# A change to a kernel

A Trainium2 kernel in raw Bass. Each change is traced through the code before it is run; then its result is given, and at the end why.

## The inputs

From the reference program:

~~~python
D_MODEL = 1024
BATCH = 1
SEQ = 256
DEPTH = 2
HEAD_DIM = 64
BLOCK = 128
A_Q_HEADS = 8
A_KV_HEADS = 2
A_WINDOW = 128
B_Q_HEADS = 8
B_KV_HEADS = 2
CMP_LEN = 32
CMP_STRIDE = 16
CMP_HIDDEN = 128
SLC_LEN = 64
N_SLC = 16
N_LOCAL_SLC = 2
B_WINDOW = 512
D_FF = 2816
CONV_WIDTH = 3
ROPE_THETA = 10000.0
EPS = 1e-6
TINY = 1e-30
A_WIDTH = A_Q_HEADS * HEAD_DIM
A_KV_WIDTH = A_KV_HEADS * HEAD_DIM
B_WIDTH = B_Q_HEADS * HEAD_DIM
B_KV_WIDTH = B_KV_HEADS * HEAD_DIM
N_NSA_GATES = 3 * B_Q_HEADS
IN_SIZES = (A_WIDTH, A_KV_WIDTH, A_KV_WIDTH,
            B_WIDTH, B_KV_WIDTH, B_KV_WIDTH, B_KV_WIDTH, B_KV_WIDTH, B_KV_WIDTH, B_KV_WIDTH,
            N_NSA_GATES, D_MODEL, D_MODEL)
IN_COLS = sum(IN_SIZES)
MIX_WIDTH = D_MODEL
ATTN_HEADS = 8
ATTN_HEAD_DIM = 64
ATTN_DIM = ATTN_HEADS * ATTN_HEAD_DIM
CONV_DIM = D_MODEL // 4
POOL_WINDOWS = (2, 4, 8, 16)
N_POOL_GROUPS = len(POOL_WINDOWS)
POOL_DIM = D_MODEL // 4
POOL_GD = POOL_DIM // N_POOL_GROUPS
Q_BLOCK = 128
def setup_inputs(seed=0):
    out = dict(first_inputs(seed))
    for name, value in second_inputs(seed + 1).items():
        if name != "x":
            out[name + "_2"] = value
    return out
def setup_inputs(seed=0):
    import zlib
    import numpy as np
    out = dict(_drawn_inputs(seed))
    spreads = {}
    factors = {'cmp_b1': 4.194, 'ffn_conv_b': 3.927, 'pool_scale_2': 4.378}
    for name, (base, spread) in spreads.items():
        noise = np.random.default_rng([zlib.crc32(name.encode()), seed]).standard_normal(out[name].shape)
        drawn = base * np.exp(spread * noise) if base else spread * noise
        out[name] = __import__('jax').numpy.asarray(drawn.astype(out[name].dtype))
    for name, factor in factors.items():
        out[name] = (out[name] * factor).astype(out[name].dtype)
    return out
~~~

## The kernel

This version passes the check below. Parts that the changes do not touch are left out, as marked.

~~~python
from contextlib import ExitStack
import numpy as np
import concourse.bass as bass
from concourse import mybir
F32 = mybir.dt.float32
F32R = mybir.dt.float32r
I32 = mybir.dt.int32
ALU = mybir.AluOpType
ACT = mybir.ActivationFunctionType
AX_X = mybir.AxisListType.X
ds = bass.ds
P = 128
S = 256
D = 1024
KD = D // P
DEPTH = 2
FF = 2816
KF = FF // P
HD = 64
EPS = 1e-6
TINY = 1e-30
NEG = -1e30
SCALE = HD ** -0.5
GATE_COL = 2048
GA_COL = GATE_COL + 24
N_CMP = 15
RING, RAW = 4, 3
CH = 2048
# ... lines 29 to 42 left out
def host_constants():
    c = np.zeros((P, CONST_COLS), np.float32)
    def put(name, a):
        at, w = CONST_AT[name]
# ... lines 47 to 61 left out
    put("count", 1.0 / np.minimum(np.arange(1, 17)[None, None, :], width[:, :, None]))
    put("width", 1.0 / width)
# ... lines 64 to 72 stand in the diff
        self.size, self.free = [], []
        self.one = [self.first_block() for _ in range(DEPTH)]
        self.two = [self.second_block() for _ in range(DEPTH)]
    def wide(self, tiles, size=CH):
        c, t = self.chunks, self.tiles
        self.chunks, self.tiles = c + 1, t + tiles
        self.size.append(size)
        self.free.append(("sum", self.tiles))
        return c, t
    def token_major(self, groups, skew):
        n, c0, base = len(groups), self.chunks, self.passes
        def done(i, th):
            return base + i + 1 + (skew if th and i >= n - skew else 0)
        for i, (_, ks) in enumerate(groups):
# ... lines 87 to 96 left out
        return self.token_major([(dh, list(range(x, y))) for dh in range(2) for x, y in zip(cuts, cuts[1:])], 3)
    def out(self):
# ... lines 99 to 106 stand in the diff
        return p
    def second_block(self):
        p = {"up": [self.up()], "down": [self.down()]}
        p["in"] = [self.wide(2) for _ in range(10)]
# ... lines 111 to 114 left out
PLAN = Plan()
QA, KA, KS, KW, VW, QB, KCB, VCB, VA, VS = 0, 4, 5, 6, 7, 8, 12, 13, 14, 15
PLACE = [QA, QA + 1, QA + 2, QA + 3, KA, VA, QB, QB + 1, QB + 2, QB + 3, KCB, VCB, KS, VS, KW, VW]
ROPE = [0, 1, 2, 3, 4, 6, 7, 8, 9, 12, 14]
VALS = [5, 13, 15]
KEYS = [(4, KA), (12, KS), (14, KW)]
UNITS = [(g, qb, hs) for g in range(2) for qb, hs in
         ((0, [4 * g + r for r in range(4)]), (1, [4 * g, 4 * g + 1]), (1, [4 * g + 2, 4 * g + 3]))]
MAPS = [(u, 0) for u in range(6)] + [(u, b) for u in range(6) for b in (1, 2)]
LAST_MAP = list(range(6)) + [7 + 2 * u for u in range(6)]
def build(nc, a, out):
    ctx = ExitStack()
    top = [(nc.sbuf_base + 31) // 32 * 32]
    def sb(name, shape, dt=F32, at=None):
        size = (int(np.prod(shape[1:])) * 4 + 31) // 32 * 32
        if at is None:
            at = top[0]
            top[0] += size
        return nc.alloc_sbuf_tensor_at(name, list(shape), dt, offset=at), at, at + size
    raw = sb("raw", [P, RAW, CH])[0]
    whi = [sb(f"whi{n}", [P, CH], F32R)[0] for n in range(RING)]
    wlo = [sb(f"wlo{n}", [P, CH], F32R)[0] for n in range(RING)]
    hsA = sb("hsA", [P, KD, 2 * S], F32R)[0]
    hsB, hsB_at, hsB_end = sb("hsB", [P, KD, 2 * S], F32R)
    hid, ws_at, ws_end = sb("hid", [P, KF, 2 * S], F32R)
    X = sb("X", [P, 2, D])[0]
    G1 = sb("G1", [P, D])[0]
# ... lines 142 to 148 stand in the diff
    const = sb("const", [P, CONST_COLS])[0]
    nones = sb("nones", [P, P])[0]
    col = sb("col", [P, 2])[0]
# ... lines 152 to 172 stand in the diff
    HB, _, hb_end = sb("HB", [P, 2, S], at=cb_end)
    assert hb_end <= hsB_end
    w = [ws_at]
    def ws(name, shape, dt=F32):
        h, _, w[0] = sb(name, shape, dt, at=w[0])
        assert w[0] <= ws_end, (name, w[0], ws_end)
        return h
# ... lines 180 to 188 stand in the diff
    w[0] = ws_at
    SG = ws("SG", [P, 4, S])
    TA = ws("TA", [P, 4, S])
    MX = ws("MX", [P, 2, S])
# ... lines 193 to 196 left out
    SPA = ws("SPA", [P, 2, 384])
    SPB = ws("SPB", [P, 2, 384])
# ... lines 199 to 208 left out
    PCT = U1[0:16, 8:16, :].rearrange("p (n j) t -> p n (j t)", n=4)
    bank = [ctx.enter_context(nc.psum_tensor(f"bank{n}", [P, 512], F32)) for n in range(8)]
    def C(name):
        at, n = CONST_AT[name]
        return const[:, at:at + n]
    ident = C("ident")
# ... lines 215 to 224 left out
    sum_ready, low_ready, tile_out, pass_done = sem("sum_ready"), sem("low_ready"), sem("tile_out"), sem("pass_done")
# ... lines 226 to 232 left out
    cosmul_ready, rope_done, kswap_done = sem("cosmul_ready"), sem("rope_done"), sem("kswap_done")
    vt_ready, vt_out = sem("vt_ready"), sem("vt_out")
    cmp_in, cmp_hi, cmp_rhs, cmp_hid = sem("cmp_in"), sem("cmp_hi"), sem("cmp_rhs"), sem("cmp_hid")
    cmp_kv, cmp_kv_out = sem("cmp_kv"), sem("cmp_kv_out")
    cmp_z, cmp_x, cmp_e, cmp_p = sem("cmp_z"), sem("cmp_x"), sem("cmp_e"), sem("cmp_p")
    cmp_t, cmp_t_out = sem("cmp_t"), sem("cmp_t_out")
    scores_ready, nmax_ready, exp_ready, inv_ready = sem("scores_ready"), sem("nmax_ready"), sem("exp_ready"), sem("inv_ready")
    probs_ready, pt_ready, pt_out, pv_done = sem("probs_ready"), sem("pt_ready"), sem("pt_out"), sem("pv_done")
    o_hi, o_done = sem("o_hi"), sem("o_done")
# ... lines 242 to 284 left out
        return 4 * (n - 1) + (2 + 2 * th if STAGES[n - 1]["late"] else 3 + th)
    THREE = [n != 0 for n in range(LAST)]
# ... lines 287 to 303 stand in the diff
        def __init__(self, eng, s):
            self.eng, self.s, self.n = eng, s, 0
        def link(self, ins):
            self.n += 1
            ins.then_inc(self.s, 1)
            self.eng.wait_ge(self.s, self.n)
    @block.sync
    def _(sp):
# ... lines 312 to 315 left out
        def load(c, pieces):
            if c >= RAW:
                sp.wait_ge(wlo_ready, 2 * (c - RAW) + 2)
            for dst, src in pieces:
                sp.dma_start(dst, src).then_inc(landed[c % RAW], 16)
# ... lines 321 to 337 left out
        def gate(L, j, c):
            two(c, [a["w_in"][L, :, GA_COL + b * D + j * P:GA_COL + b * D + j * P + P] for b in range(2)])
# ... lines 340 to 345 left out
        at = CONST_AT["mask_cmp"][0]
        sp.dma_start(posi[:, :], a["positions"][0:1, :].broadcast_to([P, S])).then_inc(consts_in, 16)
        sp.dma_start(const[:, at:], a["const"][:, at:]).then_inc(consts_in, 16)
# ... lines 349 to 352 left out
        for L, p in enumerate(PLAN.one):
            n = 2 * L
            for s, (c, _) in enumerate(p["in"]):
                panel(c, a["w_in"][L], s * 256)
                if c == 1:
# ... lines 358 to 370 stand in the diff
                else:
                    d = raw[:, c % RAW, :].rearrange("p (b k n) -> p b k n", b=2, n=256)
                    load(c, [(d[:, b], a[nm][L, :, x * 256:x * 256 + 256].rearrange("(k p) n -> p k n", p=P))
                             for b, nm in enumerate(("w_branch_a", "w_branch_b"))])
# ... lines 375 to 380 left out
        for L, p in enumerate(PLAN.two):
# ... lines 382 to 400 left out
    def _(act):
        seq = Seq(act, act_seq)
        cut, squares = [0], [0]
        def f(out_, in_, func, **kw):
            if func == ACT.Copy:
                return nc.scalar.activation(out_, in_, func, **kw)
            kw.setdefault("bias", 0.0)
            kw.setdefault("scale", 1.0)
            return nc.scalar.activation(out_, in_, func, **kw)
        def split_to(c, part=1):
            while cut[0] < min(2 * c + part + 1, 2 * PLAN.chunks):
                c_, part_ = cut[0] // 2, cut[0] % 2
                cut[0] += 1
                if part_ == 0:
                    act.wait_ge(landed[c_ % RAW], 32 * (c_ // RAW) + 32)
                    slot_free(act, c_)
                x, y = parts(c_)[part_]
                f(whi[c_ % RING][:, x:y], raw[:, c_ % RAW, x:y], ACT.Copy).then_inc(whi_ready, 1)
        def low_copy(t, n=S, scale=1.0):
            act.wait_ge(sum_ready, t + 1)
            if t in EXTRA:
                act.wait_ge(tile_out, t - 3)
            f(low[:, t % 4, 0:n], tile_bank(t)[:, n:2 * n], ACT.Copy, scale=scale).then_inc(low_ready, 1)
# ... lines 424 to 482 left out
        for th in range(2):
            high(0, th)
            split_to(th)
        split_to(2)
        act.wait_ge(angles_ready, 2)
        f(sinT[:, :], ang[:, 3, :], ACT.Sin)
# ... lines 489 to 505 stand in the diff
                    act.wait_ge(wg_in, 16 * DEPTH)
                    f(wgs[:, :, :, 0:24], wg[:, :, :, :], ACT.Copy).then_inc(wg_hi, 1)
                if c == 4:
                    act.wait_ge(gates_part, L + 1)
                    f(GS[:, :], bank[4][0:48, :], ACT.Copy).then_inc(gates_copied, 1)
# ... lines 511 to 518 left out
                for n, (t, place) in enumerate(KEYS):
                    if t // 2 + 1 == c:
                        act.wait_ge(rope_done, 11 * L + ROPE.index(t) + 1)
                        f(KSW[HD:P, n, :], U1[0:HD, place, :], ACT.Copy)
                        f(KSW[0:HD, n, :], U1[HD:P, place, :], ACT.Copy).then_inc(kswap_done, 1)
                for n, t in enumerate(VALS):
# ... lines 525 to 557 stand in the diff
                    if m >= 2:
                        act.wait_ge(pv_done, done + m - 1)
                    f(PT[:, m % 2, :], bank[6 + m % 2][:, :], ACT.Copy).then_inc(pt_out, 1)
                if i < len(MAPS):
# ... lines 562 to 580 stand in the diff
                for m in range(2):
                    j = 2 * x + m
                    act.wait_ge(mix_ready, 8 * L + j + 1)
                    f(MS[:, j, 0:S], MX[:, m, :], ACT.Copy).then_inc(mix_hi, 1)
            for n_, (kind, x, c, t) in enumerate(p["branch"]):
# ... lines 586 to 588 left out
                if kind == "gate":
                    act.wait_ge(tile_out, t + 2)
# ... lines 591 to 597 left out
            for j, (c, t) in enumerate(p["up"]):
# ... lines 599 to 606 left out
                for n in range(2):
# ... lines 608 to 611 left out
                    f(CB[:, s, n, :], UB[:, s, n, 2:S + 2], ACT.Identity,
                      scale=convT[:, 2, k:k + 1], bias=convT[:, 3, k:k + 1]).then_inc(c0_ready, 1)
# ... lines 614 to 617 left out
        for L, p in enumerate(PLAN.two):
# ... lines 619 to 675 left out
    def _(dve):
        seq = Seq(dve, dve_seq)
        v = nc.vector
        cut = [0]
        def split_to(c, part=1):
            while cut[0] < min(2 * c + part + 1, 2 * PLAN.chunks):
                c_, part_ = cut[0] // 2, cut[0] % 2
                cut[0] += 1
                dve.wait_ge(whi_ready, cut[0])
                x, y = parts(c_)[part_]
                v.tensor_tensor(wlo[c_ % RING][:, x:y], raw[:, c_ % RAW, x:y], whi[c_ % RING][:, x:y].bitcast(F32), ALU.subtract)\
                    .then_inc(wlo_ready, 1)
        def tile_sum(t, dst, n=S, scale=1.0):
            b = t % 4
            dve.wait_ge(low_ready, t + 1)
            if scale == 1.0:
                v.tensor_tensor(dst, tile_bank(t)[:, 0:n], low[:, b, 0:n], ALU.add).then_inc(tile_out, 1)
            else:
                v.scalar_tensor_tensor(dst, tile_bank(t)[:, 0:n], scale, low[:, b, 0:n], ALU.mult, ALU.add).then_inc(tile_out, 1)
# ... lines 695 to 789 left out
        def parameters():
# ... lines 791 to 793 left out
                v.tensor_copy(convT[:, k, :], bank[5][:, (1 + k) * P:(1 + k) * P + 88])
# ... lines 795 to 805 stand in the diff
                dve.wait_ge(swap_ready, 11 * L + r + 1)
                v.tensor_tensor(tm[:, r % 2, :], bank[6 + r % 2][:, 0:S], sinT[:, :], ALU.mult).then_inc(swap_used, 1)
                dve.wait_ge(swap_used, 11 * L + r + 1)
                dve.wait_ge(cosmul_ready, 11 * L + r + 1)
                v.tensor_tensor(dst, cq[:, r % 2, :], tm[:, r % 2, :], ALU.add).then_inc(rope_done, 1)
            def cmp_build(n):
                dve.wait_ge(tile_out, t0 + 10 + n + 1)
                dst = PB[:, n, 0:480].rearrange("p (k g c) -> p k g c", g=2, c=N_CMP)
                pos = posT[:, L * 64 + n * 32:L * 64 + n * 32 + 32].rearrange("p (k e) -> p k e", e=2)
                for g in range(2):
                    src = U1[HD * g:HD * g + HD, KCB + n, :].rearrange("p (c l) -> p l c", l=16)
# ... lines 817 to 823 left out
            def cmp_lo(n):
                dve.wait_ge(cmp_hi, 2 * L + n + 1)
                v.tensor_tensor(RH[:, n, :, 30:60], PB[:, n, 0:480].rearrange("p (k c) -> p k c", c=30),
                                RH[:, n, :, 0:30].bitcast(F32), ALU.subtract).then_inc(cmp_rhs, 1)
            for c in range(12):
                split_to(in_cs[c] + 3)
                if c in (7, 8):
                    cmp_lo(c - 7)
# ... lines 832 to 843 stand in the diff
                    dve.wait_ge(wg_hi, 1)
                    v.tensor_tensor(wgs[:, :, :, 24:48], wg[:, :, :, :], wgs[:, :, :, 0:24].bitcast(F32), ALU.subtract)\
                        .then_inc(wg_split, 1)
                for r, t in enumerate(ROPE):
                    if t // 2 + 1 == c:
# ... lines 849 to 855 stand in the diff
            mask = C("mask_cmp").rearrange("p (b c) -> p b c", b=2)
            for qb in range(2):
# ... lines 858 to 861 left out
            rowsP = PC[:, :, :, 0:N_CMP].rearrange("p b h c -> p (b h) c")
            def per_row(k):
                return stc[:, k, :].unsqueeze(2).broadcast_to([P, 16, N_CMP])
# ... lines 865 to 899 stand in the diff
                if 0 <= m < len(MAPS):
# ... lines 901 to 908 stand in the diff
                        v.tensor_tensor(s_[:, 3, 0:nh], s_[:, 2, 0:nh],
                                        gate[:, 8 * qb + hs[0]:8 * qb + hs[0] + nh, br], ALU.mult).then_inc(inv_ready, 1)
                    else:
                        seq.link(v.tensor_tensor(s_[:, 1, 0:nh], s_[:, 1, 0:nh], s_[:, 2, 0:nh], ALU.add))
                        v.reciprocal(s_[:, 3, 0:nh], s_[:, 1, 0:nh]).then_inc(inv_ready, 1)
                m = i - SKEW - 2
# ... lines 915 to 924 stand in the diff
                    dve.wait_ge(mix_hi, 8 * L + j + 1)
                    v.tensor_tensor(MS[:, j, S:2 * S], MX[:, m, :], MS[:, j, 0:S].bitcast(F32), ALU.subtract).then_inc(mix_split, 1)
            for n_, (kind, x, c, t) in enumerate(p["branch"]):
# ... lines 928 to 945 left out
            def conv(j):
                y = CB[:, j % 2]
                for k in (1, 0):
                    for n in range(2):
                        at = L * 44 + j + 22 * n
# ... lines 951 to 972 left out
        for L, p in enumerate(PLAN.two):
# ... lines 974 to 1013 left out
    def _(pool):
        seq = Seq(pool, pool_seq)
        g_ = nc.gpsimd
        def product(hid0, j, other, t=None):
            if hid0 + j:
                pool.wait_ge(hid_ready, hid0 + j)
            pool.wait_ge(act_ready, hid0 + j + 1)
            if t is not None:
                pool.wait_ge(tile_out, t + 2)
            x, y = CB[:, j % 2, 0, :], other
            dst = hid[:, j, :]
            g_.tensor_tensor(HB[:, j % 2, :], x, y, ALU.mult)
            seq.link(g_.tensor_tensor(dst[:, 0:S], x, y, ALU.mult))
            g_.tensor_tensor(dst[:, S:2 * S], HB[:, j % 2, :], dst[:, 0:S].bitcast(F32), ALU.subtract).then_inc(hid_ready, 1)
# ... lines 1028 to 1048 left out
        for L, p in enumerate(PLAN.one):
            t0 = p["in"][0][1]
            for r, t in enumerate(ROPE):
                pool.wait_ge(tile_out, t0 + t + 1)
                if r >= 2:
                    pool.wait_ge(rope_done, 11 * L + r - 1)
                g_.tensor_tensor(cq[:, r % 2, :], U1[:, PLACE[t], :], cosT[:, :], ALU.mult).then_inc(cosmul_ready, 1)
            for m, (u, br) in enumerate(MAPS):
                nh = len(UNITS[u][2])
# ... lines 1058 to 1065 stand in the diff
                sg = gate_place(j)
                pool.wait_ge(sg_ready, 16 * L + 2 * j + 2)
                pool.wait_ge(tile_out, p["mix_tile"][q] + 2 * m + 2)
# ... lines 1069 to 1072 left out
                g_.tensor_tensor(MX[:, m, :], TA[:, 2 * m, :], TA[:, 2 * m + 1, :], ALU.add).then_inc(mix_ready, 1)
# ... lines 1074 to 1076 left out
        for L, p in enumerate(PLAN.two):
            def ffn(k):
                for j, (_, t) in enumerate(p["up"][k]):
                    product(KF * (DEPTH + 2 * L + k), j, UB[:, j % 2, 1, 2:S + 2], t)
                pool.wait_ge(hid_ready, KF * (DEPTH + 2 * L + k + 1))
# ... lines 1082 to 1086 left out
            for n in range(2):
                gb, y, t = U2[:, 12 + n, :], U2[:, 14 + n, :], U2[:, 16 + n, :]
                def tap(k):
                    at = CV2 + 6 * L + 2 * k + n
# ... lines 1091 to 1099 left out
            for n in range(2):
                p_ = U2[:, 18 + n, :]
# ... lines 1102 to 1112 left out
                g_.tensor_tensor(p_, d, p_, ALU.subtract).then_inc(pool_in, 1)
# ... lines 1114 to 1116 left out
    def _(pe):
        mm = nc.tensor.matmul
# ... lines 1119 to 1141 stand in the diff
            return (m * KD + k) * P
        def two_tiles(ct, at):
            c, t = ct
            chunk_here(c)
            for m in range(2):
                tile(t + m, c, [(at(m, k), hsA[:, k, :]) for k in range(KD)])
# ... lines 1148 to 1154 left out
        def enter(n, chunks, at):
            def both(k, th):
                return hsA[:, k, :].rearrange("p (x t) -> p x t", x=2)[:, :, th * P:th * P + P]
            for c, t in chunks:
                pe.wait_ge(whi_ready, 2 * c + 2)
                for dh in range(2):
                    pe.wait_ge(hs_ready, h_at(n, 0, dh))
                    for m in range(2):
                        if dh == 0 and t + m >= 4 and t + m not in EXTRA:
                            pe.wait_ge(tile_out, t + m - 3)
                        out_ = tile_bank(t + m)[:, :].rearrange("p (x t) -> p x t", x=2)[:, :, 0:P]
# ... lines 1166 to 1169 left out
            for c, t in chunks:
                chunk_here(c)
                for dh in range(2):
                    pe.wait_ge(hs_ready, h_at(n, 1, dh))
                    for m in range(2):
                        b, s = tile_bank(t + m), c % RING
                        out_ = b[:, :].rearrange("p (x t) -> p x t", x=2)[:, :, P:2 * P]
# ... lines 1177 to 1181 left out
        def token_major(n, src, waits=None, insert=None):
# ... lines 1183 to 1207 left out
            for i in range(steps - skew, steps):
                if i < steps - 1 or n == LAST:
                    products(i, 1).then_inc(pass_done, 1)
                else:
                    ks = groups[i][1]
# ... lines 1213 to 1222 left out
        pe.wait_ge(ident_in, 16)
        transposes(0, 0)
# ... lines 1225 to 1236 stand in the diff
                    for k in range(KD):
                        ins = mm(bank[4][0:48, :], wgs[:, L, k, :], hsA[:, k, :], start=k == 0, stop=k == KD - 1, **g32)
                    ins.then_inc(gates_part, 1)
                if c == 5:
                    pe.wait_ge(gates_copied, L + 1)
                    for b in range(2):
                        g_ = bank[4][:, 24 * b:24 * b + 24]
# ... lines 1244 to 1254 left out
                for t in (2 * c - 2, 2 * c - 1):
                    if t in ROPE:
                        r = ROPE.index(t)
                        pe.wait_ge(tile_out, t0 + t + 1)
# ... lines 1259 to 1262 left out
                    if t in VALS:
                        n = VALS.index(t)
                        pe.wait_ge(tile_out, t0 + t + 1)
# ... lines 1266 to 1269 left out
                        else:
                            pe.wait_ge(tile_out, t0 + 6)
# ... lines 1272 to 1283 stand in the diff
            pe.wait_ge(swap_used, 11 * L + len(ROPE))
            mm(bank[6][:, 0:30], w2cur[:, :, :].rearrange("p r d -> p (r d)"), HC[:, 0, :], start=True, stop=True, **g32)
            for g in range(2):
# ... lines 1287 to 1292 stand in the diff
                for h in range(8):
                    r, at = HD * (h % 2), (4 * qb + h // 2) * 16
# ... lines 1295 to 1316 stand in the diff
                        r = HD * (h % 2)
                        q_ = (QR if br else U1)[r:r + HD, h // 2, qb * P:qb * P + P]
# ... lines 1319 to 1335 stand in the diff
                    u, br = MAPS[m]
                    g, qb, hs = UNITS[u]
# ... lines 1338 to 1353 stand in the diff
                if kind == "gate":
                    two_tiles((c, t), in_pair)
# ... lines 1356 to 1365 left out
        for L, p in enumerate(PLAN.two):
# ... lines 1367 to 1443 left out
~~~

## The check

Each version is built for the chip and then run in the instruction-level simulator with its race detector on. The run must end, and the outputs must be finite and agree with the reference within bounds. A version can fail by a data race, a semaphore race, a deadlock, NaN or inf, wrong values, a read of memory that it has not written, or a refusal by the build. The simulator fills memory that was never written with NaN and refuses most reads of bytes that still belong to an earlier tile.

## Change 1, to the kernel above

~~~diff
--- before.py
+++ after.py
@@ -64,9 +64,10 @@
     put("freq", np.float32(10000.0) ** (-(i % 32).astype(np.float32) / np.float32(32)))
     put("sign", np.where(i % 64 < 32, -1.0, 1.0))
     return c
-EARLY = 3
-BRANCH = [("mix", 0), ("gate", 3), ("mix", 1), ("gate", 4), ("gate", 5), ("mix", 2), ("gate", 6), ("gate", 7), ("mix", 3)]
-SKEW = 3
+EARLY = 4
+BRANCH = [("mix", 0), ("gate", 4), ("mix", 1), ("gate", 5), ("mix", 2), ("gate", 6), ("gate", 7), ("mix", 3)]
+SKEW = 4
+RINGP = 5
 class Plan:
     def __init__(self):
         self.chunks, self.tiles, self.passes = 0, 0, 0
@@ -99,8 +100,11 @@
         return self.token_major([(dh, list(range(x, x + 4))) for dh in range(2) for x in (0, 4)], 3)
     def first_block(self):
         p = {"in": [self.wide(2) for _ in range(8)]}
-        early, p["cmp"] = [self.wide(2)], [self.wide(1), self.wide(1)]
-        p["early"] = early + [self.wide(2), self.wide(2)]
+        p["early"], p["cmp"] = [], []
+        for j in range(EARLY):
+            p["early"].append(self.wide(2))
+            if j < 2:
+                p["cmp"].append(self.wide(1))
         p["branch"] = [(kind, x, *self.wide(4 if kind == "mix" else 2)) for kind, x in BRANCH]
         p["mix_tile"] = [t for kind, _, _, t in p["branch"] if kind == "mix"]
         p["out"], p["up"], p["down"] = self.out(), self.up(), self.down()
@@ -142,7 +146,7 @@
     G2 = sb("G2", [P, D])[0]
     low, low_at, _ = sb("low", [P, 4, S])
     ns = sb("ns", [P, 2, 8])[0]
-    cq = sb("cq", [P, 2, S])[0]
+    cq, cq_at, _ = sb("cq", [P, 2, S])
     tm = sb("tm", [P, 2, S])[0]
     cosT = sb("cosT", [P, S])[0]
     sinT = sb("sinT", [P, S])[0]
@@ -152,21 +156,23 @@
     vecT = sb("vecT", [P, 20])[0]
     convT = sb("convT", [P, 4, 88])[0]
     posT = sb("posT", [P, P])[0]
+    V1 = sb("V1", [P, 3, 2, P])[0]
     w2all = sb("w2all", [P, DEPTH, 2, HD])[0]
     w2cur = sb("w2cur", [P, 2, HD])[0]
-    wg = sb("wg", [P, DEPTH, KD, 24])[0]
     wgs = sb("wgs", [P, DEPTH, KD, 48], F32R)[0]
     sink = sb("sink", [P, DEPTH, 8])[0]
     nsink = sb("nsink", [P, DEPTH, 8])[0]
+    sink8 = sb("sink8", [P, DEPTH, 8])[0]
     poolw = sb("poolw", [P, DEPTH, 2, P])[0]
     gates = sb("gates", [P, 2, 24])[0]
-    st = sb("st", [P, 4, 4, 4])[0]
+    st = sb("st", [P, RINGP, 4, 4])[0]
     stc = sb("stc", [P, 4, 16])[0]
     KC = sb("KC", [P, 30])[0]
-    VC = [sb(f"VC{L}", [16, 2, HD], at=low_at + 4 * S * ((PLAN.one[L]["early"][2][1] + 2) % 4))[0] for L in range(DEPTH)]
+    VC = sb("VC", [16, 2, HD], at=cq_at)[0]
     H = sb("H", [P, 2, D], at=hsB_at)[0]
     GS = sb("GS", [48, 2 * S], at=hsB_at)[0]
     RH = sb("RH", [P, 2, 16, 60], F32R, at=hsB_at + 8192)[0]
+    wg = sb("wg", [P, DEPTH, KD, 24], at=hsB_at + 8192)[0]
     HC = sb("HC", [P, 2, 30], at=hsB_at + 8192 + 7680)[0]
     UB, _, ub_end = sb("UB", [P, 2, 2, S + 2], at=hsB_at)
     CB, _, cb_end = sb("CB", [P, 2, 2, S], at=ub_end)
@@ -180,9 +186,8 @@
     U1 = ws("U1", [P, 16, S])
     QR = ws("QR", [P, 4, S])
     KSW = ws("KSW", [P, 3, S])
-    V1 = ws("V1", [P, 3, 2, P])
     rows_at = w[0]
-    PB = ws("PB", [P, 4, 512])
+    PB = ws("PB", [P, RINGP, 512])
     PC = sb("PC", [P, 2, 8, 16], at=w[0])[0]
     PT = ws("PT", [P, 2, 512])
     SGE = ws("SGE", [P, 6, S])
@@ -287,17 +292,20 @@
     EXTRA = [p["up"][2][1] for p in PLAN.one] + [p["in"][2][1] for p in PLAN.one[1:]] + [p[k][2][1] for p in PLAN.two for k in ("in",)] + \
             [p["up"][f][2][1] for p in PLAN.two for f in range(2)]
     EXTRA = {t + m: 4 + m for t in EXTRA for m in range(2)}
+    PLACED = {p["early"][3][1] + m: 2 + m for p in PLAN.one for m in range(2)}
     def tile_bank(t):
-        return bank[EXTRA.get(t, t % 4)]
+        return bank[EXTRA[t] if t in EXTRA else PLACED.get(t, t % 4)]
     def gate_place(j):
+        if j == 3:
+            return tm[:, :, :]
         return SGE[:, 2 * j:2 * j + 2, :] if j < EARLY else SG[:, 2 * (j % 2):2 * (j % 2) + 2, :]
-    def o_places(o, p):
+    def o_places(o):
         g, qb, hs = UNITS[o % 6]
-        r, j0, nj = HD * p, 4 * (o // 6) + hs[0] // 2, len(hs) // 2
-        src = bank[2 + o % 2][0:HD, 0:len(hs) * P].rearrange("d (j e q) -> d j e q", e=2, q=P)[:, :, p, :]
-        return (lambda part: hsB[r:r + HD, j0:j0 + nj, part * S + qb * P:part * S + qb * P + P]), src
+        j0, nj = 4 * (o // 6) + hs[0] // 2, len(hs) // 2
+        src = bank[2 + o % 2][:, 0:nj * P].rearrange("d (j q) -> d j q", q=P)
+        return (lambda part: hsB[:, j0:j0 + nj, part * S + qb * P:part * S + qb * P + P]), src
     def score_place(i, x, keys):
-        return bank[(0 if i % 2 else 4) + x % 2][:, x // 2 * keys:x // 2 * keys + keys]
+        return bank[(4 if i % 2 else 0) + x % 2][:, x // 2 * keys:x // 2 * keys + keys]
     def z_bank(h):
         return bank[(4, 5, 2, 3)[h % 4]]
     class Seq:
@@ -358,13 +366,13 @@
                     sp.dma_start(const[:, P:at], a["const"][:, P:at]).then_inc(masks_in, 16)
                 if s == 6:
                     gains(n + 1)
-            gate(L, 0, p["early"][0][0])
-            for k, (c, _) in enumerate(p["cmp"]):
-                v = a["cmp_w1"][L, k].rearrange("(k p) n -> p k n", p=P)
-                d = raw[:, c % RAW, :].rearrange("p (k n) -> p k n", n=P)
-                load(c, [(d[:, x:x + 8], v[:, x:x + 8]) for x in (0, 8)])
-            for j in range(1, EARLY):
+            for j in range(EARLY):
                 gate(L, j, p["early"][j][0])
+                if j < 2:
+                    c = p["cmp"][j][0]
+                    v = a["cmp_w1"][L, j].rearrange("(k p) n -> p k n", p=P)
+                    d = raw[:, c % RAW, :].rearrange("p (k n) -> p k n", n=P)
+                    load(c, [(d[:, x:x + 8], v[:, x:x + 8]) for x in (0, 8)])
             for kind, x, c, _ in p["branch"]:
                 if kind == "gate":
                     gate(L, x, c)
@@ -489,17 +497,17 @@
         f(cosT[:, :], ang[:, 4, :], ACT.Sin).then_inc(tables_ready, 1)
         for L, p in enumerate(PLAN.one):
             n0, t0 = 2 * L, p["in"][0][1]
-            in_cs = [c for c, _ in p["in"]] + [p["early"][0][0]] + [c for c, _ in p["cmp"]] + [p["early"][1][0]]
+            in_cs = [c for c, _ in p["in"]] + [p[k][n][0] for n in range(2) for k in ("early", "cmp")]
             for c in range(12):
                 split_to(in_cs[c] + 3)
                 if c in (7, 8):
                     n = c - 7
                     act.wait_ge(cmp_in, 2 * L + n + 1)
                     f(RH[:, n, :, 0:30], PB[:, n, 0:480].rearrange("p (k c) -> p k c", c=30), ACT.Copy).then_inc(cmp_hi, 1)
-                if c in (9, 10):
-                    low_copy(p["cmp"][c - 9][1], n=30)
+                if c in (9, 11):
+                    low_copy(p["cmp"][c // 2 - 4][1], n=30)
                 else:
-                    t = p["early"][1][1] if c == 11 else t0 + 2 * c
+                    t = p["early"][c // 2 - 4][1] if c > 7 else t0 + 2 * c
                     low_copy(t)
                     low_copy(t + 1)
                 if c == 3 and L == 0:
@@ -525,33 +533,37 @@
                     if t // 2 + 1 == c:
                         act.wait_ge(vt_ready, 3 * L + n + 1)
                         f(V1[:, n, :, :], bank[5][:, 0:S].rearrange("p (b k) -> p b k", k=P), ACT.Copy).then_inc(vt_out, 1)
-                if c in (9, 10):
-                    n = c - 9
+                if c in (9, 11):
+                    n = c // 2 - 4
                     act.wait_ge(tile_out, p["cmp"][n][1] + 1)
                     f(HC[:, n, :], HC[:, n, :], ACT.Gelu_apprx_tanh,
                       bias=vecT[:, B1 + 2 * L + n:B1 + 2 * L + n + 1]).then_inc(cmp_hid, 1)
+            third, fourth = p["early"][2][1], p["early"][3][1]
+            low_copy(third)
             act.wait_ge(cmp_kv, L + 1)
-            act.wait_ge(tile_out, p["early"][1][1] + 2)
+            act.wait_ge(rope_done, 11 * L + len(ROPE))
             f(KC[:, :], bank[6][:, 0:30], ACT.Copy)
-            f(VC[L][0:N_CMP, :, :], bank[6][0:N_CMP, P:2 * P].rearrange("p (g d) -> p g d", g=2), ACT.Copy).then_inc(cmp_kv_out, 1)
-            split_to(p["early"][2][0] + 3)
+            f(VC[0:N_CMP, :, :], bank[6][0:N_CMP, P:2 * P].rearrange("p (g d) -> p g d", g=2), ACT.Copy).then_inc(cmp_kv_out, 1)
+            split_to(p["early"][3][0] + 2)
+            low_copy(third + 1)
             act.wait_ge(cmp_x, L + 1)
             f(PC[:, :, :, 0:N_CMP], PC[:, :, :, 0:N_CMP], ACT.Exp, scale=SCALE).then_inc(cmp_e, 1)
-            for t in range(2):
-                low_copy(p["early"][2][1] + t)
-            for n in range(4):
-                act.wait_ge(cmp_t, 4 * L + n + 1)
-                f(PCT[0:N_CMP, n, :], bank[4 + n][0:N_CMP, :], ACT.Copy).then_inc(cmp_t_out, 1)
             done = len(MAPS) * L
             for i in range(len(MAPS) + SKEW + 3):
+                if i in (1, 2):
+                    low_copy(fourth + i - 1)
+                if i in (2, 3):
+                    for n in (2 * i - 4, 2 * i - 3):
+                        act.wait_ge(cmp_t, 4 * L + n + 1)
+                        f(PCT[0:N_CMP, n, :], bank[6 + n % 2][0:N_CMP, :], ACT.Copy).then_inc(cmp_t_out, 1)
+                if i == 4:
+                    split_to(p["early"][3][0] + 3)
                 m = i - SKEW - 2
                 if m in LAST_MAP:
                     o = LAST_MAP.index(m)
                     act.wait_ge(pv_done, done + m + 1)
-                    for h in range(2):
-                        dst, src = o_places(o, h)
-                        ins = f(dst(0), src, ACT.Copy)
-                    ins.then_inc(o_hi, 1)
+                    dst, src = o_places(o)
+                    f(dst(0), src, ACT.Copy).then_inc(o_hi, 1)
                 m = i - SKEW
                 if 0 <= m < len(MAPS):
                     act.wait_ge(pt_ready, done + m + 1)
@@ -562,19 +574,22 @@
                     u, br = MAPS[i]
                     nh = len(UNITS[u][2])
                     keys = 512 // nh
-                    s_ = st[:, i % 4]
+                    s_ = st[:, i % RINGP]
                     act.wait_ge(nmax_ready, done + i + 1)
                     if br == 0:
                         f(s_[:, 2, 0:nh], s_[:, 2, 0:nh], ACT.Exp)
-                    for x in range(nh):
-                        p_ = PB[:, i % 4, x * keys:(x + 1) * keys]
-                        ins = f(p_, p_, ACT.Exp, bias=s_[:, 0, x:x + 1], scale=SCALE, accum_out=s_[:, 1, x:x + 1])
+                    if nh == 4:
+                        ins = f(PB[:, i % RINGP, :], PB[:, i % RINGP, :], ACT.Exp, scale=SCALE)
+                    else:
+                        for x in range(nh):
+                            p_ = PB[:, i % RINGP, x * keys:(x + 1) * keys]
+                            ins = f(p_, p_, ACT.Exp, bias=s_[:, 0, x:x + 1], scale=SCALE, accum_out=s_[:, 1, x:x + 1])
                     ins.then_inc(exp_ready, 1)
             def sigmoids(j):
                 g_ = gate_place(j)
                 for n in range(2):
                     f(g_[:, n, :], g_[:, n, :], ACT.Sigmoid).then_inc(sg_ready, 1)
-            act.wait_ge(tile_out, p["early"][2][1] + 2)
+            act.wait_ge(tile_out, fourth + 2)
             for j in range(EARLY):
                 sigmoids(j)
             def mixed_hi(x):
@@ -795,11 +810,12 @@
             v.tensor_copy(convT[:, 3, :], bank[4][:, S:S + 88])
             seq.link(v.tensor_copy(posT[:, :], bank[4][:, S + P:S + 2 * P]))
             dve.wait_ge(params_in, 16 * N_PARAMS)
+            v.tensor_scalar(sink8[:, :, :], sink[:, :, :], 1.0 / SCALE, None, ALU.mult)
             v.tensor_scalar(nsink[:, :, :], sink[:, :, :], -1.0, None, ALU.mult).then_inc(params_ready, 1)
             dve.wait_ge(params_ready, 1)
         for L, p in enumerate(PLAN.one):
             n0, t0 = 2 * L, p["in"][0][1]
-            in_cs = [c for c, _ in p["in"]] + [p["early"][0][0]] + [c for c, _ in p["cmp"]] + [p["early"][1][0]]
+            in_cs = [c for c, _ in p["in"]] + [p[k][n][0] for n in range(2) for k in ("early", "cmp")]
             def rope(r):
                 t = ROPE[r]
                 dst = U1[:, PLACE[t], :] if t < 6 or t > 9 else QR[:, t - 6, :]
@@ -832,12 +848,12 @@
                 if c < 8:
                     for t in (2 * c, 2 * c + 1):
                         tile_sum(t0 + t, U1[:, PLACE[t], :])
-                elif c in (8, 11):
-                    j = 0 if c == 8 else 1
+                elif c in (8, 10):
+                    j = c // 2 - 4
                     for n in range(2):
                         tile_sum(p["early"][j][1] + n, gate_place(j)[:, n, :])
                 else:
-                    tile_sum(p["cmp"][c - 9][1], HC[:, c - 9, :], n=30)
+                    tile_sum(p["cmp"][c // 2 - 4][1], HC[:, c // 2 - 4, :], n=30)
                 if c == 2 and L == 0:
                     parameters()
                 if c == 3 and L == 0:
@@ -849,7 +865,10 @@
                         rope(r)
                 if c in (6, 7):
                     cmp_build(c - 6)
-            split_to(p["early"][2][0] + 3)
+            third, fourth = p["early"][2][1], p["early"][3][1]
+            tile_sum(third, gate_place(2)[:, 0, :])
+            split_to(p["early"][3][0] + 2)
+            tile_sum(third + 1, gate_place(2)[:, 1, :])
             dve.wait_ge(gates_ready, L + 1)
             dve.wait_ge(cmp_z, L + 1)
             z = [bank[7 - 2 * par][:, 0:P].rearrange("p (b h c) -> p b h c", b=2, h=4) for par in range(2)]
@@ -865,35 +884,47 @@
             seq.link(v.tensor_reduce(stc[:, 0, :], rowsP, AX_X, ALU.max))
             seq.link(v.tensor_scalar(stc[:, 0, :], stc[:, 0, :], 0.1 * NEG, None, ALU.max))
             v.tensor_tensor(rowsP, rowsP, per_row(0), ALU.subtract).then_inc(cmp_x, 1)
-            dve.wait_ge(cmp_e, L + 1)
-            seq.link(v.tensor_reduce(stc[:, 1, :], rowsP, AX_X, ALU.add))
-            seq.link(v.tensor_scalar(stc[:, 1, :], stc[:, 1, :], TINY, None, ALU.max))
-            seq.link(v.reciprocal(stc[:, 2, :], stc[:, 1, :]))
             gate = gates[:, :, :].rearrange("p b (h n) -> p (b h) n", n=3)
-            seq.link(v.tensor_tensor(stc[:, 3, :], stc[:, 2, :], gate[:, :, 0], ALU.mult))
-            v.tensor_tensor(rowsP, rowsP, per_row(3), ALU.mult).then_inc(cmp_p, 1)
-            for n in range(2):
-                tile_sum(p["early"][2][1] + n, gate_place(2)[:, n, :])
+            def cmp_normalize():
+                dve.wait_ge(cmp_e, L + 1)
+                seq.link(v.tensor_reduce(stc[:, 1, :], rowsP, AX_X, ALU.add))
+                seq.link(v.tensor_scalar(stc[:, 1, :], stc[:, 1, :], TINY, None, ALU.max))
+                seq.link(v.reciprocal(stc[:, 2, :], stc[:, 1, :]))
+                seq.link(v.tensor_tensor(stc[:, 3, :], stc[:, 2, :], gate[:, :, 0], ALU.mult))
+                v.tensor_tensor(rowsP, rowsP, per_row(3), ALU.mult).then_inc(cmp_p, 1)
             done = len(MAPS) * L
             for i in range(len(MAPS) + SKEW + 3):
+                if i == 1:
+                    cmp_normalize()
+                if i in (2, 3):
+                    tile_sum(fourth + i - 2, gate_place(3)[:, i - 2, :])
+                if i == 4:
+                    split_to(p["early"][3][0] + 3)
                 if i < len(MAPS):
                     u, br = MAPS[i]
                     g, qb, hs = UNITS[u]
                     nh = len(hs)
                     keys = 512 // nh
-                    s_ = st[:, i % 4]
+                    s_ = st[:, i % RINGP]
                     m_ = C("mask_c" if br else "mask_a")[:, (1 - qb) * P:2 * P]
                     dve.wait_ge(scores_ready, done + i + 1)
-                    if i >= 4:
-                        dve.wait_ge(pt_ready, done + i - 3)
+                    if i >= RINGP:
+                        dve.wait_ge(pt_ready, done + i - RINGP + 1)
                     for x in range(nh):
-                        ins = v.tensor_tensor_reduce(PB[:, i % 4, x * keys:(x + 1) * keys], score_place(i, x, keys),
+                        ins = v.tensor_tensor_reduce(PB[:, i % RINGP, x * keys:(x + 1) * keys], score_place(i, x, keys),
                                                      m_, 1.0, 3 * NEG, ALU.add, ALU.max, s_[:, 0, x:x + 1])
                     seq.link(ins)
-                    if br:
+                    hd = slice(hs[0], hs[0] + nh)
+                    if nh == 4:
+                        if br == 0:
+                            seq.link(v.tensor_tensor(s_[:, 0, 0:nh], s_[:, 0, 0:nh], sink8[:, L, hd], ALU.max))
+                            v.scalar_tensor_tensor(s_[:, 2, 0:nh], s_[:, 0, 0:nh], -SCALE, sink[:, L, hd], ALU.mult, ALU.add)
+                        all_ = PB[:, i % RINGP, :].rearrange("p (h k) -> p h k", h=nh)
+                        v.tensor_tensor(all_, all_, s_[:, 0, 0:nh].unsqueeze(2).broadcast_to([P, nh, keys]), ALU.subtract)\
+                            .then_inc(nmax_ready, 1)
+                    elif br:
                         v.tensor_scalar(s_[:, 0, 0:nh], s_[:, 0, 0:nh], -SCALE, None, ALU.mult).then_inc(nmax_ready, 1)
                     else:
-                        hd = slice(hs[0], hs[0] + nh)
                         seq.link(v.scalar_tensor_tensor(s_[:, 0, 0:nh], s_[:, 0, 0:nh], -SCALE, nsink[:, L, hd], ALU.mult, ALU.min))
                         v.tensor_tensor(s_[:, 2, 0:nh], s_[:, 0, 0:nh], sink[:, L, hd], ALU.add).then_inc(nmax_ready, 1)
                 m = i - 1
@@ -901,8 +932,10 @@
                     u, br = MAPS[m]
                     g, qb, hs = UNITS[u]
                     nh = len(hs)
-                    s_ = st[:, m % 4]
+                    s_ = st[:, m % RINGP]
                     dve.wait_ge(exp_ready, done + m + 1)
+                    if nh == 4:
+                        seq.link(v.tensor_reduce(s_[:, 1, 0:nh], PB[:, m % RINGP, :].rearrange("p (h k) -> p h k", h=nh), AX_X, ALU.add))
                     if br:
                         seq.link(v.tensor_scalar(s_[:, 1, 0:nh], s_[:, 1, 0:nh], TINY, None, ALU.max))
                         seq.link(v.reciprocal(s_[:, 2, 0:nh], s_[:, 1, 0:nh]))
@@ -915,10 +948,8 @@
                 if m in LAST_MAP:
                     o = LAST_MAP.index(m)
                     dve.wait_ge(o_hi, 12 * L + o + 1)
-                    for h in range(2):
-                        dst, src = o_places(o, h)
-                        ins = v.tensor_tensor(dst(1), src, dst(0).bitcast(F32), ALU.subtract)
-                    ins.then_inc(o_done, 1)
+                    dst, src = o_places(o)
+                    v.tensor_tensor(dst(1), src, dst(0).bitcast(F32), ALU.subtract).then_inc(o_done, 1)
             def mixed_lo(x):
                 for m in range(2):
                     j = 2 * x + m
@@ -1058,8 +1089,8 @@
                 keys = 512 // nh
                 pool.wait_ge(inv_ready, len(MAPS) * L + m + 1)
                 for x in range(nh):
-                    p_ = PB[:, m % 4, x * keys:(x + 1) * keys]
-                    ins = g_.tensor_scalar(p_, p_, st[:, m % 4, 3, x:x + 1], 1.0, ALU.mult, ALU.mult)
+                    p_ = PB[:, m % RINGP, x * keys:(x + 1) * keys]
+                    ins = g_.tensor_scalar(p_, p_, st[:, m % RINGP, 3, x:x + 1], 1.0, ALU.mult, ALU.mult)
                 ins.then_inc(probs_ready, 1)
             for j in range(KD):
                 q, m = j // 2, j % 2
@@ -1119,23 +1150,26 @@
         g32 = dict(skip_group_check=True)
         def chunk_here(c):
             pe.wait_ge(wlo_ready, 2 * c + 2)
-        def tile(t, c, ks, n=S):
-            b, slot = t % 4, c % RING
+        def tile(t, c, ks, beside=None, n=S):
+            out_, slot = tile_bank(t), c % RING
             assert t not in EXTRA
             if t >= 4:
                 pe.wait_ge(tile_out, t - 3)
             for x, (at, rhs) in enumerate(ks):
                 def high():
-                    return mm(bank[b][:, 0:2 * n], whi[slot][:, at:at + P], rhs[:, 0:2 * n], start=x == 0, stop=False, **g32)
+                    return mm(out_[:, 0:2 * n], whi[slot][:, at:at + P], rhs[:, 0:2 * n], start=x == 0, stop=False, **g32)
                 def lower():
-                    return mm(bank[b][:, n:2 * n], wlo[slot][:, at:at + P], rhs[:, 0:n], start=False, stop=False, **g32)
+                    return mm(out_[:, n:2 * n], wlo[slot][:, at:at + P], rhs[:, 0:n], start=False, stop=False, **g32)
                 if x % 2:
                     lower()
                     ins = high()
                 else:
                     high()
                     ins = lower()
-            ins.then_inc(sum_ready, 1)
+                if x == len(ks) - 1:
+                    ins.then_inc(sum_ready, 1)
+                if beside is not None:
+                    beside(x)
         def in_panel(m, k):
             return k * 256 + m * P
         def in_pair(m, k):
@@ -1225,12 +1259,35 @@
         transposes(0, 1)
         for L, p in enumerate(PLAN.one):
             n0, t0 = 2 * L, p["in"][0][1]
+            def compress(n):
+                c, t = p["cmp"][n]
+                out_, slot = tile_bank(t), c % RING
+                def product(m):
+                    def of(x):
+                        k = 8 * m + x
+                        if k == 0:
+                            chunk_here(c)
+                            pe.wait_ge(tile_out, t - 3)
+                            pe.wait_ge(cmp_rhs, 2 * L + n + 1)
+                        mm(out_[:, 0:60], whi[slot][:, k * P:k * P + P], RH[:, n, k, :], start=k == 0, stop=False, **g32)
+                        ins = mm(out_[:, 30:60], wlo[slot][:, k * P:k * P + P], RH[:, n, k, 0:30], start=False, stop=k == 15, **g32)
+                        if k == 15:
+                            ins.then_inc(sum_ready, 1)
+                    return of
+                return product
+            def early_tile(j, m, beside=None):
+                c, t = p["early"][j]
+                chunk_here(c)
+                tile(t + m, c, [(in_pair(m, k), hsA[:, k, :]) for k in range(KD)], beside)
             first = 3 if THREE[n0] else 2
             for c in range(9):
                 if c == 0:
                     enter(n0, p["in"][:first], in_panel)
+                elif c == 8:
+                    for m in range(2):
+                        early_tile(0, m, compress(0)(m))
                 elif c >= first:
-                    two_tiles((p["in"] + p["early"])[c], in_panel if c < 8 else in_pair)
+                    two_tiles(p["in"][c], in_panel)
                 if c == 4:
                     pe.wait_ge(wg_split, 1)
                     pe.wait_ge(params_ready, 1)
@@ -1272,12 +1329,9 @@
                         for b in range(2):
                             ins = nc.tensor.transpose(bank[5][:, b * P:b * P + P], U1[:, PLACE[t], b * P:b * P + P], ident)
                         ins.then_inc(vt_ready, 1)
-            for n in range(2):
-                c, t = p["cmp"][n]
-                chunk_here(c)
-                pe.wait_ge(cmp_rhs, 2 * L + n + 1)
-                tile(t, c, [(k * P, RH[:, n, k, :]) for k in range(16)], n=30)
-            two_tiles(p["early"][1], in_pair)
+            for m in range(2):
+                early_tile(1, m, compress(1)(m))
+            early_tile(2, 0)
             pe.wait_ge(cmp_hid, 2 * L + 2)
             pe.wait_ge(vt_out, 3 * L + 3)
             pe.wait_ge(cur_ready, L + 1)
@@ -1287,6 +1341,7 @@
                 ins = mm(bank[6][0:N_CMP, P + HD * g:P + HD * g + HD], HC[:, 1, N_CMP * g:N_CMP * g + N_CMP], w2all[:, L, 1, :],
                          start=True, stop=True, **g32)
             ins.then_inc(cmp_kv, 1)
+            early_tile(2, 1)
             pe.wait_ge(cmp_kv_out, L + 1)
             pe.wait_ge(rope_done, 11 * L + len(ROPE))
             for qb in range(2):
@@ -1295,22 +1350,17 @@
                     ins = mm(bank[7 - 2 * (h % 2)][:, at:at + N_CMP], U1[r:r + HD, QB + h // 2, qb * P:qb * P + P],
                              KC[r:r + HD, N_CMP * (h // 4):N_CMP * (h // 4) + N_CMP], start=True, stop=True, **g32)
             ins.then_inc(cmp_z, 1)
-            two_tiles(p["early"][2], in_pair)
-            pe.wait_ge(cmp_p, L + 1)
-            for n in range(4):
-                g, qb = n // 2, n % 2
-                for x in range(4):
-                    ins = nc.tensor.transpose(bank[4 + n][0:N_CMP, x * P:(x + 1) * P], PC[:, qb, 4 * g + x, 0:N_CMP], ident)
-                ins.then_inc(cmp_t, 1)
+            third, fourth = p["early"][2][1], p["early"][3][1]
             pe.wait_ge(kswap_done, 3 * L + 3)
-            pe.wait_ge(cmp_t_out, 4 * L + 4)
-            pe.wait_ge(tile_out, p["early"][2][1] + 2)
+            pe.wait_ge(tile_out, third + 2)
             done = len(MAPS) * L
             for i in range(len(MAPS) + SKEW + 1):
                 if i < len(MAPS):
                     u, br = MAPS[i]
                     g, qb, hs = UNITS[u]
                     keys = 512 // len(hs)
+                    if i == 1:
+                        pe.wait_ge(cmp_x, L + 1)
                     if i >= 2:
                         pe.wait_ge(nmax_ready, done + i - 1)
                     for x, h in enumerate(hs):
@@ -1319,17 +1369,30 @@
                         k_ = (U1[r:r + HD, (KA, KS, KW)[br], 0:keys] if h % 2 == g else KSW[r:r + HD, br, 0:keys])
                         ins = mm(score_place(i, x, keys), q_, k_, start=True, stop=True, **g32)
                     ins.then_inc(scores_ready, 1)
+                if i < 2:
+                    early_tile(3, i)
+                if i in (2, 3):
+                    pe.wait_ge(cmp_p, L + 1)
+                    for n in (2 * i - 4, 2 * i - 3):
+                        g, qb = n // 2, n % 2
+                        if i == 3:
+                            pe.wait_ge(cmp_t_out, 4 * L + n - 1)
+                        for x in range(4):
+                            ins = nc.tensor.transpose(bank[6 + n % 2][0:N_CMP, x * P:(x + 1) * P], PC[:, qb, 4 * g + x, 0:N_CMP], ident)
+                        ins.then_inc(cmp_t, 1)
                 m = i - SKEW
                 if 0 <= m < len(MAPS):
                     nh = len(UNITS[MAPS[m][0]][2])
                     nk = 4 // nh
                     pe.wait_ge(probs_ready, done + m + 1)
-                    if m >= 2:
+                    if m < 2:
+                        pe.wait_ge(cmp_t_out, 4 * L + m + 3)
+                    else:
                         pe.wait_ge(pt_out, done + m - 1)
                     for kb in range(nk):
                         for x in range(nh):
                             ins = nc.tensor.transpose(bank[6 + m % 2][:, (kb * nh + x) * P:(kb * nh + x + 1) * P],
-                                                      PB[:, m % 4, (x * nk + kb) * P:(x * nk + kb + 1) * P], ident)
+                                                      PB[:, m % RINGP, (x * nk + kb) * P:(x * nk + kb + 1) * P], ident)
                     ins.then_inc(pt_ready, 1)
                 m = i - SKEW - 1
                 if 0 <= m < len(MAPS):
@@ -1338,16 +1401,23 @@
                     nh = len(hs)
                     n = nh * P
                     o = m if br == 0 else 6 + u
-                    O = bank[2 + o % 2][0:HD, 0:n]
                     pe.wait_ge(pt_out, done + m + 1)
+                    if m < 2:
+                        pe.wait_ge(tile_out, fourth + 2)
                     if br < 2 and o >= 2:
                         pe.wait_ge(o_done, 12 * L + o - 1)
+                    def every_other(ap, e):
+                        return ap.rearrange("k (j e q) -> k j e q", e=2, q=P)[:, :, e, :]
                     if br == 1:
                         x0 = (hs[0] - 4 * g) * P
-                        mm(O, VC[L][0:N_CMP, g, :], PCT[0:N_CMP, 2 * g + qb, x0:x0 + n], start=True, stop=False, **g32)
+                        for e in range(2):
+                            mm(bank[2 + o % 2][HD * e:HD * e + HD, 0:n // 2], VC[0:N_CMP, g, :],
+                               every_other(PCT[0:N_CMP, 2 * g + qb, x0:x0 + n], e), start=True, stop=False, **g32)
                     for kb in range(qb + 1):
-                        ins = mm(O, V1[:, br, kb, HD * g:HD * g + HD], PT[:, m % 2, kb * n:kb * n + n],
-                                 start=br == 0 and kb == 0, stop=br != 1 and kb == qb, **g32)
+                        for e in range(2):
+                            ins = mm(bank[2 + o % 2][HD * e:HD * e + HD, 0:n // 2], V1[:, br, kb, HD * g:HD * g + HD],
+                                     every_other(PT[:, m % 2, kb * n:kb * n + n], e),
+                                     start=br == 0 and kb == 0, stop=br != 1 and kb == qb, **g32)
                     ins.then_inc(pv_done, 1)
             pe.wait_ge(o_done, 12 * L + 12)
             for kind, x, c, t in p["branch"]:
~~~

### Trace

1. Inventory, in diff order.
- Constants: EARLY 4, SKEW 4, RINGP 5, BRANCH loses gate 3.
- Plan: chunks become early0, cmp0, early1, cmp1, early2, early3.
- Memory: `V1` leaves the workspace, `sink8` is new, `st` and `PB` have 5 slots, `VC` lies on `cq`, `wg` lies on `RH`'s bytes.
- PSUM: `PLACED` puts early3 in banks 2 and 3. Score banks swap parity. `o_places` reads 128 partitions.
- SP: load order.
- ACT and DVE: new split and copy order, `cmp_normalize`, batched exponent for nh = 4.
- Pool: `% RINGP`.
- PE: compress products interleaved with early tiles, cmp transposes in banks 6 and 7, PV split by head parity.

2. Tile and chunk numbers, L = 0. In uses tiles 0 to 15, early0 16-17, cmp0 18, early1 19-20, cmp1 21, early2 22-23, early3 24-25, branch 26 to 49. The old plan had 24 + 26 = 50 tiles; the new has 26 + 24 = 50. Chunks are 22 in both. If up holds 22 two-tile chunks (its definition is left out), L = 1 starts at 94, so its early2 falls in banks 0 and 1.
SP issues gate 0, cmp 0, gate 1, cmp 1, gate 2, gate 3, the same order as the chunks.

3. Workspace bytes. U1 16384 + QR 4096 + KSW 3072 + PB 10240 + PT 4096 + SGE 6144 = 44032, limit 45056. Permanent growth is V1 3072 + sink8 64 + st 64 − wg 1536 = 1664.
The visible permanent buffers come to about 208000 bytes without `const`, whose width is left out. With some 830 columns the sum is near 211300, against about 212,800. The total cannot be closed from printed lines; a small risk of refusal remains.

4. Is `wg` overwritten too early? It is loaded at the start and read at c = 3 by ACT and by the DVE subtract. `RH` is first written by ACT at c = 7 after `act.wait_ge(cmp_in, 2 * L + n + 1)`, which comes from DVE at c = 6, later in DVE's FIFO. `H` ends at hsB_at + 8192. No byte is shared while both live.

5. `VC` on `cq`. ACT now waits `rope_done, 11 * L + len(ROPE)`; each increment follows the DVE read of `cq`, which followed Pool's write. L = 1's Pool writes wait for L = 1 tiles, which come after all of L = 0's PV.
Gate 3 in `tm`: written by DVE at i = 2 and 3, after the rope instructions and the `seq.link` waits that follow them.

6. Does the sum order hold with interleaving? In tile 17, x = 7 increments `sum_ready`, then `beside(7)` runs k = 15 and increments for tile 18. The order 16, 17, 18 matches ACT's `low_copy` order. For cmp0, `tile_out, t - 3` = 15 is met by DVE's tile 14 at c = 7; `cmp_rhs` 1 is given earlier in that same trip. For cmp1, 18 needs tiles 16 and 17, summed at c = 8, and both PE products are already finished. No cycle.
Splits: chunk 11 at c = 8 needs chunk 7's 16 tiles; chunk 14 at c = 11 needs sum 21; chunk 15 before the loop needs sum 22. PE reaches each without those chunks.

7. Between c = 11 and the maps. PE issues tile 22, then waits `cmp_hid`; ACT's GELU at c = 11 needs tile 21, summed by DVE at c = 11. ACT copies tile 22, waits `cmp_kv`, copies bank 6, splits 15, copies tile 23. PE issues tile 23 after the KC products and its `tile_out` 20 is given at c = 10. DVE sums 22, splits 15, sums 23. This closes.

8. Banks in the map loop. i = 0 scores use 0 and 1, after `pe.wait_ge(tile_out, third + 2)`. i = 1 uses 4 and 5; z lies in 5 and 7, and `pe.wait_ge(cmp_x, L + 1)` covers DVE's reads. Tile 24 goes to bank 2, last held by tile 22, also covered by `third + 2`. Cmp transposes n = 0, 1 in banks 6, 7 follow `cmp_kv_out` and `cmp_x`; n = 2, 3 wait `cmp_t_out` 1 and 2. Map 0's transposes wait 3, map 1's wait 4. PV for m < 2 waits `fourth + 2`.

9. Loop trips for deadlock. ACT i = 2 waits `cmp_t` 1, 2; PE i = 2 needs `nmax_ready` 1 and `cmp_p`, given by DVE at i = 0 and 1. DVE i = 3 needs low 26, from ACT i = 2. PE i = 3 needs `cmp_t_out` 1 and 2, from ACT i = 2. At i = 4 chunk 16 reuses chunk 12's slot, sum 24.
DVE i = 5 waits `pt_ready` 1, PE's work at i = 4, which needs `nmax_ready` 3 and Pool's probabilities 1. Middle, i = 10: `pt_ready` 6, PE trip 9, nmax 8. Last, i = 17: 13, PE trip 16. Each looks backwards. That same `pt_ready` follows Pool's use of the `st` slot.

10. `PC` shares bytes with `PT`. ACT first writes `PT` at i = 4 after `pt_ready` 1; the Trainium skill's TensorE page states that matmuls start and complete in program order, so PE's reads of `PC` at i = 2 and 3 are over.

11. Softmax for nh = 4. DVE links the maximum, raises it with sink/SCALE, stores sink − SCALE·max in column 2, subtracts the maximum, and ACT uses `scale=SCALE`. The sum is reduced after `exp_ready`, linked, then joined with the sink term. Values equal the old form. Pool rewrites `PB` only after `inv_ready`. `sink8` is written before `params_ready`. Column 2 precedes the signalling subtract in DVE's strict FIFO.

12. PV. Head x = 2j + e goes to partitions 64e, columns j·128, and `src` reads the same layout into hsB. `start=True` on partitions 0-63 and 64-127 clears bits only in separate quadrants, by the PSUM page of the Trainium skill, so the two groups are independent. Start partition 64 is a legal column tile. br = 2 adds with no start.
Operand shape: the output is [64, n/2] in two dims, the moving operand [K, n/256, 128] in three. Element counts agree (256, or 128 for nh = 2). Whether the builder demands equal ranks is not shown; the encoding takes step/count pairs.

13. Branch. Gates 4 and 5 fill SG halves 0 and 1, gate 6 follows mix 2. The wait before that refill, and the places where `mixed_hi` and `mixed_lo` are called, are in lines left out. Sigmoid order 0 to 7 matches `16 * L + 2 * j + 2`. Branch tile 26 in bank 2 follows `o_done` 12.

14. Weighing. No printed line yields a race, a cycle or a changed value. The riskiest new access is tile 24 placed in bank 2, closed by `pe.wait_ge(tile_out, third + 2)`. What remains is builder acceptance of the strided PV operand and the tight space, both build refusals, and the unseen branch waits. The forecast is that it passes.

Verdict before the run: it passes the check (chance of passing: 75 in 100).

### Result

The version passed the check. It also gave the right result on a Trainium2 chip.

## Why change 1 passed

A near version failed with a data race:

~~~text
PsumBankConflict: PSUM bank conflict (core 0): DVE READ(bank5) and the earlier PE WRITE(bank5) both use PSUM bank 5, partitions 0-31, and nothing orders them: the earlier instruction is PE instruction #524 and engine DVE is only synchronized with PE instructions through #520.
Prior Instruction I-10548 :  PE Matmult out=[dt.float32@bank5_set+128:[[512, 128], [1, 128]]] in=[dt.float32@KSW_99_set+49152:[[768, 64], [1, 128]], dt.float32@U1_97_set+262400:[[4096, 64], [1, 128]]] start_tensor_calc=True stop_tensor_calc=True tile_size=(64, 128) tile_position=(64, 0)  update:S[scores_ready]++1
[cut]
~~~

From that version to this one:

~~~diff
--- before.py
+++ after.py
@@ -306,5 +306,5 @@
         return (lambda part: hsB[:, j0:j0 + nj, part * S + qb * P:part * S + qb * P + P]), src
     def score_place(i, x, keys):
-        return bank[(0 if i % 2 else 4) + x % 2][:, x // 2 * keys:x // 2 * keys + keys]
+        return bank[(4 if i % 2 else 0) + x % 2][:, x // 2 * keys:x // 2 * keys + keys]
     def z_bank(h):
         return bank[(4, 5, 2, 3)[h % 4]]
~~~

The place most likely to break is the first score map. Before, PE waited for `cmp_p` and `cmp_t_out` ahead of the map loop, and that also ordered DVE's reads of the compressed scores `z`. This change moves those waits to later trips. What remains before trip 0 is `kswap_done` and `pe.wait_ge(tile_out, third + 2)`. DVE gives that `tile_out` before it waits for `cmp_z`, so it says nothing about the `z` reads in `bank[7 - 2 * par]`, banks 7 and 5.

The line that keeps it right is `(4 if i % 2 else 0)`. Trip 0 writes banks 0 and 1, whose tiles `third + 2` covers. Trip 1 writes 4 and 5 after `pe.wait_ge(cmp_x, L + 1)`, which DVE signals after reading `z`.

The near version put trip 0 in banks 4 and 5. Its message shows PE writing bank5+128 from `KSW` at tile_position (64, 0): the fourth head of a four-head unit, x = 3. DVE was synchronized through #520; the write is #524, the fourth score matmul if #520 is the last `z` product. The DVE read is likely `z`; its lines are left out. The PSUM skill page gives the rule: two engines on one bank and quadrant need ordering.

The trace in hindsight. The forecast was right. Step 8 decided it: i = 0 in banks 0 and 1, i = 1 in 4 and 5, with z in 5 and 7 and `cmp_x` covering DVE's reads. The recount agrees: 44032 workspace bytes against 45056, 1664 bytes of growth, and tiles 26 to 49 for the branch. Step 14 named tile 24 as riskiest; the near version's fault was the score bank closed in step 8. The pass settles builder acceptance of the strided PV operand (step 12) and the space (step 3). Step 3's "some 830 columns" was a guess. Steps 2 and 13 rested on left-out lines, for `up` and for the branch waits.

To carry over. When a change moves a wait out from before a loop, list every PSUM bank read that the wait also ordered, and check that the loop's first trips either use other banks or wait for those reads.
